# A change to a kernel

A Trainium2 kernel in raw Bass. Each change is traced through the code before it is run; then its result is given, and at the end why.

## The inputs

From the reference program:

~~~python
D_MODEL = 1024
BATCH = 1
SEQ = 512
DEPTH = 1
N_META = 16
D_CONV_GRP = D_MODEL
CONV_WIDTH = 3
CONV_HEADS = 8
SSD_HEADS = 16
SSD_HEAD_DIM = 64
D_SSD = SSD_HEADS * SSD_HEAD_DIM
SSD_GROUPS = 4
D_STATE = 128
SSD_CONV = 4
CHUNK = 128
D_MIX = D_CONV_GRP + D_SSD
SSD_XBC = D_SSD + 2 * SSD_GROUPS * D_STATE
D_IN_PROJ = 3 * D_CONV_GRP + D_SSD + SSD_XBC + SSD_HEADS
N_EXPERTS = 32
TOP_K = 4
D_FF = D_MODEL
SWIGLU_ALPHA = 1.702
SWIGLU_LIMIT = 7.0
MOE_BLOCK = 128
EPS = 1e-5
kernel_name = "hymba_conv_ssd_moe_layer"
_drawn_inputs = setup_inputs
def setup_inputs(seed: int = 0) -> dict:
    key = jax.random.key(seed)
    ks = jax.random.split(key, 24)
    f32 = jnp.float32
    nrm = lambda k, shp, s: jax.random.normal(k, shp, f32) * s
    dt = jnp.exp(jax.random.uniform(ks[9], (DEPTH, SSD_HEADS), f32)
                 * (jnp.log(0.1) - jnp.log(0.001)) + jnp.log(0.001))
    return {
        "x": nrm(ks[0], (BATCH, SEQ, D_MODEL), 1.0),
        "meta_tokens": nrm(ks[1], (N_META, D_MODEL), 1.0),
        "norm_mix_w": 1.0 + nrm(ks[2], (DEPTH, D_MODEL), 0.02),
        "w_in": nrm(ks[3], (DEPTH, D_MODEL, D_IN_PROJ), D_MODEL ** -0.5),
        "conv_short_w": nrm(ks[4], (DEPTH, CONV_WIDTH, D_CONV_GRP), CONV_WIDTH ** -0.5),
        "conv_norm_w": 1.0 + nrm(ks[5], (DEPTH, D_CONV_GRP), 0.02),
        "ssd_conv_w": nrm(ks[6], (DEPTH, SSD_CONV, SSD_XBC), SSD_CONV ** -0.5),
        "ssd_conv_b": nrm(ks[7], (DEPTH, SSD_XBC), 0.01),
        "ssd_dt_bias": dt + jnp.log(-jnp.expm1(-dt)),
        "ssd_a_log": jnp.log(jax.random.uniform(ks[8], (DEPTH, SSD_HEADS), f32, 1.0, 16.0)),
        "ssd_d": 1.0 + nrm(ks[10], (DEPTH, SSD_HEADS), 0.1),
        "ssd_norm_w": 1.0 + nrm(ks[11], (DEPTH, D_SSD), 0.02),
        "w_out": nrm(ks[12], (DEPTH, D_MIX, D_MODEL), D_MIX ** -0.5),
        "norm_ffn_w": 1.0 + nrm(ks[13], (DEPTH, D_MODEL), 0.02),
        "router_w": nrm(ks[14], (DEPTH, D_MODEL, N_EXPERTS), D_MODEL ** -0.5),
        "router_b": nrm(ks[15], (DEPTH, N_EXPERTS), 0.01),
        "w_gate_up": nrm(ks[16], (DEPTH, N_EXPERTS, D_MODEL, 2 * D_FF), D_MODEL ** -0.5),
        "b_gate_up": nrm(ks[17], (DEPTH, N_EXPERTS, 2 * D_FF), 0.01),
        "w_down": nrm(ks[18], (DEPTH, N_EXPERTS, D_FF, D_MODEL), D_FF ** -0.5),
        "b_down": nrm(ks[19], (DEPTH, N_EXPERTS, D_MODEL), 0.01),
        "norm_final_w": 1.0 + nrm(ks[20], (D_MODEL,), 0.02),
    }
def setup_inputs(seed=0):
    import zlib
    import numpy as np
    out = dict(_drawn_inputs(seed))
    spreads = {}
    factors = {'b_gate_up': 8.0, 'b_down': 8.0, 'norm_final_w': 2.946}
    for name, (base, spread) in spreads.items():
        noise = np.random.default_rng([zlib.crc32(name.encode()), seed]).standard_normal(out[name].shape)
        drawn = base * np.exp(spread * noise) if base else spread * noise
        out[name] = __import__('jax').numpy.asarray(drawn.astype(out[name].dtype))
    for name, factor in factors.items():
        out[name] = (out[name] * factor).astype(out[name].dtype)
    return out
~~~

## The kernel

This version passes the check below. Parts that the changes do not touch are left out, as marked.

~~~python
from contextlib import ExitStack
import numpy as np
import concourse.bass as bass
from concourse import mybir
F32 = mybir.dt.float32
F32R = mybir.dt.float32r
BF16 = mybir.dt.bfloat16
I32 = mybir.dt.int32
U32 = mybir.dt.uint32
ALU = mybir.AluOpType
ACT = mybir.ActivationFunctionType
AX_X = mybir.AxisListType.X
ds = bass.ds
P = 128
D = 1024
KC = D // P
META = 16
SEQ = 512
LEN = META + SEQ
TT = SEQ // P
HEADS, HD = 16, 64
GROUPS = 4
PER_GROUP = HEADS // GROUPS
XBC_TILES = 16
EXPERTS, TOPK = 32, 4
EPS = 1e-5
ALPHA, LIMIT = 1.702, 7.0
BLOCK = 96
BLOCKS_MAX = -(-SEQ // BLOCK)
CAPACITY = BLOCKS_MAX * BLOCK
LIST = 2 * EXPERTS
PAD = 4096
# ... lines 33 to 44 stand in the diff
PAR = {}
_n = 0
# ... lines 47 to 51 left out
class Steps:
    def __init__(self, eng, sem):
        self.eng, self.sem, self.before, self.n = eng, sem, 0, 0
    def done(self, ins):
        ins.then_inc(self.sem, 1)
        self.n += 1
    def settled(self):
        self.eng.wait_ge(self.sem, self.before + self.n)
    def enter(self, i, per):
        self.start, self.per = self.before + self.n, per
        self.before, self.n = i * per + self.start, 0
    def leave(self, times):
        assert self.n == self.per, (self.n, self.per)
        self.before, self.n = self.start + self.per * times, 0
def build(nc, xT_d, xrow_d, par_d, wdt_d, win_d, wout_d, rows_d, rw_d, rb_d, moe_d, bgu_d, bd_d, out_d):
    ctx = ExitStack()
    with ctx:
        def sem(name):
            return ctx.enter_context(nc.semaphore(name))
        def sb(name, shape, dt=F32):
            return ctx.enter_context(nc.sbuf_tensor(name, shape, dt))
        acs_d = nc.dram_tensor("acs_scratch", [TT, HEADS, P], F32).ap()
        n2_d = nc.dram_tensor("n2_scratch", [SEQ, D], F32).ap()
        table_d = nc.dram_tensor("slot_table", [EXPERTS * CAPACITY, 2], I32).ap()
# ... lines 76 to 91 stand in the diff
        with nc.sbuf_tensor("reg_tq", [P, 2 * 532 + 2 * LEN], F32) as reg_tq:
            pass
# ... lines 94 to 100 stand in the diff
            if len(shape) == 2:
                v = v.rearrange("p (a b) -> p a b", a=shape[0])
            if len(shape) == 3:
                v = v.rearrange("p (a b c) -> p a b c", a=shape[0], b=shape[1])
            return v
# ... lines 106 to 122 left out
        z_sb = view(reg_v, 0, 2, SEQ)
        sq_odd = view(reg_t, 0, 2, 532)
        score = view(ring, 4 * PIECE, HEADS, P)
# ... lines 126 to 157 stand in the diff
        wdt = sb("wdt", [P, KC * HEADS])
        dtk = sb("dtk", [P, (TT + 1) * 80])
        dec = sb("dec", [P, HEADS])
        ident = sb("ident", [P, P])
# ... lines 162 to 185 left out
        blocks = sb("blocks", [P, 2 * LIST + 6], I32)
        idx_next = sb("idx_next", [P, 2], I32)
# ... lines 188 to 197 stand in the diff
        nh_ready, nl_ready = sem("nh_ready"), sem("nl_ready")
        wh_ready, wl_ready = sem("wh_ready"), sem("wl_ready")
        rs_raw, rs_root = sem("rs_raw"), sem("rs_root")
        tile_done, free_a, free_b = sem("tile_done"), sem("free_a"), sem("free_b")
# ... lines 202 to 212 left out
        yz_ready, group_done, ys_ready = sem("yz_ready"), sem("group_done"), sem("ys_ready")
# ... lines 214 to 217 left out
        n2T_done, n2T_ready, logit_done, top_ready, gate_e, m_ready = (
# ... lines 219 to 233 stand in the diff
        yk_in, o_sum, o_ms, o_ready, out_out = (
# ... lines 235 to 240 left out
        B_TILES, B_USES = 6, 8
        TD_B = XBC_TILES
        TD_C = TD_B + B_USES * TT
        WT_B = XBC_TILES
        WT_C = WT_B + B_TILES * TT
        FREE_C = 1 + XBC_TILES // 2 + 4 * TT
        FREE0 = 1 + XBC_TILES // 2
# ... lines 248 to 260 stand in the diff
            return par[:, ds(PAR[name] + at, n)]
        block = ctx.enter_context(nc.Block())
        @block.sync
        def _(sp):
# ... lines 265 to 268 left out
            sp.dma_start(slot(0)[:, 0:KC * 256], win_d[0]).then_inc(w_in[0], 16)
            sp.dma_start(wdt[:, :], wdt_d).then_inc(par_in, 16)
            sp.dma_start(slot(1)[:, 0:KC * 256], win_d[1]).then_inc(w_in[1], 16)
            sp.dma_start(rw[:, :], rw_d).then_inc(router_in, 16)
            sp.dma_start(rb[:, :], rb_d).then_inc(router_in, 16)
            def hold(sem, value):
                sp.wait_ge(sem, value)
                sp.sem_inc(sp_passed, 1)
            with sp.Fori(1, A_ITER) as i:
                for s in range(2):
                    hold(wl_ready, i * A_TILES - 1 + s)
                    sp.dma_start(slot(s)[:, 0:KC * 256], win_d[ds(2 * i + s, 1)]).then_inc(w_in[s], 16)
# ... lines 281 to 295 left out
            sp.dma_start(acs_d.rearrange("c h l -> h c l"),
                         t2[0:HEADS, META:LEN].rearrange("h (c l) -> h c l", c=TT)).then_inc(acs_out, 16)
# ... lines 298 to 300 left out
            for s in range(4):
                if s < 3:
                    sp.wait_ge(wl_ready, WT_B + B_TILES * (TT - 1) + 4 + s)
                sp.dma_start(slot(s)[:, 0:KC * 256], win_d[8 + 3 * TT + s]).then_inc(w_in[s], 16)
            sp.wait_ge(y_done, TT)
            def wout(r, s):
                sp.dma_start(slot(s)[:, 0:2 * D], wout_d[r]).then_inc(w_in[s], 16)
# ... lines 308 to 312 left out
            sp.wait_ge(y_free, TT)
# ... lines 314 to 326 stand in the diff
                if m + 2 < TT:
                    sp.dma_start(x_res[:, m % 2, :], xrow_d[(m + 2) * P:(m + 3) * P, :]).then_inc(x_res_in[m % 2], 16)
                if m == 2:
                    for n in range(8):
# ... lines 331 to 333 left out
                        else:
                            q = n % SLOTS
                            sp.dma_start(slot(q), moe_d[0, q]).then_inc(w_in[q], 16)
            sp.wait_ge(list_ready, 1)
            sp.dma_start(list_d, more_i[0:EXPERTS, 0:2]).then_inc(list_out, 16)
# ... lines 339 to 364 stand in the diff
                    sp.wait_ge(o_sum, m - 2)
                rows = yk_d[0:DUMP].rearrange("(k t) d -> t k d", k=TOPK)[m * P:(m + 1) * P]
                if 0 < m < TT - 1:
                    sp.dma_start(yk[:, m % 3 * TOPK:(m % 3 + 1) * TOPK, :], rows).then_inc(yk_in[m % 3], 16)
                else:
                    for hf in range(2):
                        sp.dma_start(yk[:, 2 * hf:2 * hf + 2, :], rows[:, 2 * hf:2 * hf + 2, :]
                                     ).then_inc(yk_in[0] if hf == 0 else yk_half[m // (TT - 1)], 16)
# ... lines 373 to 377 left out
        def _(pool):
# ... lines 379 to 409 left out
            def hold(*waits):
                for sem, value in waits:
                    pool.wait_ge(sem, value)
                pool.sem_inc(pool_passed, 1)
# ... lines 414 to 430 left out
            pool.wait_ge(table_out, 16 * TT * TOPK)
            for s in n2_out:
                pool.wait_ge(s, 16 * TT // 2)
            def gather():
                g.indirect_dma_start(out=xg[0:BLOCK, :], out_offset=None, in_=n2_d,
                                     in_offset=bass.IndirectOffsetOnAxis(ap=idx_next[0:BLOCK, 0:1].bitcast(U32), axis=0),
                                     bounds_check=SEQ - 1, oob_is_err=False).then_inc(x_in, 16)
            def scatter():
                g.indirect_dma_start(out=yk_d, in_=y_sb[0:BLOCK, :], in_offset=None,
                                     out_offset=bass.IndirectOffsetOnAxis(ap=idx_prev[0:BLOCK, 1:2].bitcast(U32), axis=0),
                                     bounds_check=DUMP + BLOCK - 1, oob_is_err=False).then_inc(y_out, 16)
            pool.dma_start(idx_next[0:BLOCK, :], table_d[0:BLOCK, :]).then_inc(idx_in, 16)
            pool.wait_ge(idx_in, 16)
# ... lines 444 to 476 stand in the diff
            hold((y_out, n_blocks * 16 + 16))
        @block.scalar
        def _(act):
# ... lines 480 to 489 left out
            for c in range(KC):
                act.wait_ge(norm_ready, c + 1)
                a.copy(n_hi[:, c, :], nT[:, c, :]).then_inc(nh_ready, 1)
            def split(n, done, s, t, here=None):
                if here is not None:
                    act.wait_ge(w_in[s], here)
                if done is not None:
                    act.wait_ge(tile_done, done)
                a.copy(w_hi[:, n % 2, :], slot(s)[:, t * KC * P:(t + 1) * KC * P]).then_inc(wh_ready, 1)
# ... lines 499 to 507 left out
            for c in range(TT + 1):
                lo, hi = (0, META) if c == 0 else (META + (c - 1) * P, META + c * P)
# ... lines 510 to 567 left out
            for k in range(KC):
# ... lines 569 to 583 left out
                if g >= 2:
                    act.wait_ge(ys_ready, 2 * g - 2)
# ... lines 586 to 589 left out
            def root(m):
                act.wait_ge(h2_ready, m + 1)
                a.activation(junk, h2[:, m, :], ACT.Square, accum_out=small[:, m:m + 1]).then_inc(h2_ss, 1)
                act.wait_ge(rs_raw, GROUPS + 1 + m)
                a.activation(small[:, m:m + 1], small[:, m:m + 1], ACT.Sqrt).then_inc(rs_root, 1)
            def route(m):
                act.wait_ge(n2T_done, m + 1)
                act.wait_ge(logit_done, m)
                a.copy(n2T.rearrange("p c t -> p (c t)"),
                       bank[:, 2 * m:2 * m + 2, :].rearrange("p a b -> p (a b)")).then_inc(n2T_ready, 1)
# ... lines 600 to 611 stand in the diff
            route(1)
# ... lines 613 to 658 stand in the diff
                act.wait_ge(o_sum, m + 1)
                a.activation(junk, o_sb[m], ACT.Square, accum_out=small[:, m:m + 1]).then_inc(h2_ss, 1)
# ... lines 661 to 663 left out
        def _(dve):
# ... lines 665 to 667 left out
            def rooted(base=None):
                roots[0] += 1
                dve.wait_ge(rs_root, roots[0] if base is None else base)
# ... lines 671 to 673 left out
            for hf in range(2):
                v.tensor_scalar(t1[:, hf * HALF:(hf + 1) * HALF], pair(hf, 0, HALF), 1.0 / D, EPS, ALU.mult, ALU.add
                                ).then_inc(free[hf], 1)
# ... lines 677 to 708 left out
            for c in range(TT + 1):
                lo, hi = (0, META) if c == 0 else (META + (c - 1) * P, META + c * P)
# ... lines 711 to 737 left out
            v.tensor_tensor(xw[0:META, :, :], bank[0:META, 4:6, :].rearrange("p a (h d) -> p (a h) d", d=HD),
                            dtk[0:META, 32:48].unsqueeze(2).to_broadcast([META, HEADS, HD]), ALU.mult).then_inc(meta_x, 1)
            dve.wait_ge(meta_done, 1)
            v.tensor_copy(state.rearrange("p h d -> p (h d)"),
# ... lines 742 to 749 stand in the diff
                    return i * 4 + FREE0 + n
# ... lines 751 to 756 left out
                def head_norms(i, gated=None):
# ... lines 758 to 763 left out
                    for t in range(2):
                        yc = y_turns[:, ds(i * 2 + t, 1), :].rearrange("p o l -> p (o l)")
                        v.scalar_tensor_tensor(yc, yc, par[:, ds(i * 2 + (t + PAR["conv_norm"] - 2), 1)],
                                               sqb[:, t, 0:SEQ], ALU.mult, ALU.mult).then_inc(yc_ready, 1)
# ... lines 768 to 879 left out
            def choose(m):
# ... lines 881 to 898 left out
                v.tensor_copy(m_bf[:, m * EXPERTS:(m + 1) * EXPERTS], logit).then_inc(m_ready, 1)
# ... lines 900 to 902 left out
                gm = gates[:, m * TOPK:(m + 1) * TOPK]
                steps.done(v.tensor_scalar(gm, gm, small[:, 6:7], None, ALU.mult))
            def place(m):
# ... lines 906 to 908 left out
                steps.done(v.tensor_tensor(picked, onehot[:, m * TOPK:(m + 1) * TOPK, :],
                                           posb[:, m, :].unsqueeze(1).to_broadcast([P, TOPK, EXPERTS]), ALU.mult))
                steps.settled()
                pm = pos_f[:, m * TOPK:(m + 1) * TOPK]
# ... lines 913 to 922 stand in the diff
            place(0)
# ... lines 924 to 951 left out
            for k in range(TOPK):
                for m in range(TT):
# ... lines 954 to 956 left out
                    else:
                        ins = v.scalar_tensor_tensor(gm[:, m, :], onehot[:, c, :], gates[:, c:c + 1], gm[:, m, :],
                                                     ALU.mult, ALU.add)
# ... lines 960 to 1008 stand in the diff
                b = 2 * (m % 2)
                v.tensor_tensor(h2[:, m, :], h2[:, m, :], bank[:, b:b + 2, :].rearrange("p a b -> p (a b)"), ALU.add
# ... lines 1011 to 1038 left out
        def _(pe):
            mm = nc.tensor.matmul
# ... lines 1041 to 1071 left out
            for c in range(TT + 1):
                lo, hi = (0, META) if c == 0 else (META + (c - 1) * P, META + c * P)
# ... lines 1074 to 1089 left out
            with pe.Fori(0, TT) as i:
# ... lines 1091 to 1128 left out
                for t in range(2):
                    pe.wait_ge(sq_ready, i * 2 + (KC + 1 + t))
                    pe.wait_ge(free[t], i * 4 + FREE0 + 3)
                    mm(pair(t, 0, SEQ), ones[:, :], sqb[:, t, 0:SEQ], start=True, stop=True).then_inc(tile_done, 1)
# ... lines 1133 to 1139 left out
            for k in range(KC):
# ... lines 1141 to 1143 left out
                pe.wait_ge(free[k % 2], FREE_C + k // 2)
                for c in range(KC):
# ... lines 1146 to 1154 stand in the diff
            pe.wait_ge(state_ready, TT + 1)
# ... lines 1156 to 1164 left out
            def wout_here(r):
                pe.wait_ge(w_in[WOUT_SLOT[r]], 16 * WOUT_USE[r])
# ... lines 1167 to 1229 left out
            pe.sem_inc(out_done, 1)
# ... lines 1231 to 1233 left out
            def x_transposes(n):
                pe.wait_ge(x_in, n * 16)
                for c in range(KC):
                    ins = nc.tensor.transpose(bank[:, 6 + c // 4, (c % 4) * BLOCK:(c % 4 + 1) * BLOCK],
                                              xg[0:BLOCK, c * P:(c + 1) * P], ident[0:BLOCK, 0:BLOCK])
                ins.then_inc(xtr_done, 1)
            pe.wait_ge(gm_ready, 1)
            for m in range(TT):
                ins = nc.tensor.transpose(bank[0:EXPERTS, 5, m * P:(m + 1) * P], gm[:, m, :], ident[:, :])
            ins.then_inc(gmT_done, 1)
# ... lines 1244 to 1305 stand in the diff
            for m in range(TT):
# ... lines 1307 to 1312 left out
def kernel(**inputs):
# ... lines 1314 to 1334 left out
    w_in = a["w_in"][0]
# ... lines 1336 to 1340 left out
    win = np.stack([tiled(np.concatenate([w_in[:, m:m + P], w_in[:, n:n + P]], axis=1)) for m, n in pairs])
# ... lines 1342 to 1357 stand in the diff
    args = [nc.dram_tensor(k, x.shape, mybir.dt.from_np(x.dtype), kind="ExternalInput").ap() for k, x in arrays.items()]
    out = nc.dram_tensor("out_0", (SEQ, D), F32, kind="ExternalOutput").ap()
# ... lines 1360 to 1362 left out
~~~

## The check

Each version is built for the chip and then run in the instruction-level simulator with its race detector on. The run must end, and the outputs must be finite and agree with the reference within bounds. A version can fail by a data race, a semaphore race, a deadlock, NaN or inf, wrong values, a read of memory that it has not written, or a refusal by the build. The simulator fills memory that was never written with NaN and refuses most reads of bytes that still belong to an earlier tile.

## Change 1, to the kernel above

~~~diff
--- before.py
+++ after.py
@@ -33,12 +33,13 @@
 GU, DN = 8, 4
 PIECE = KC * 256
 PIECES = GU + DN
-BUFFERS = 3
-POOL_PIECES = (5, 10)
-N_POOL = len(POOL_PIECES)
-N_DVE = PIECES - N_POOL
+LANES, LANE = 4, 32
+OWN = 384
+BANK_FF = OWN // 2
+SHARED = 128
+Y_OWN, Y_SHARED = 768, 256
+DUMP = TOPK * SEQ
 FF_HALF = 512
-DUMP = TOPK * SEQ
 SLOTS = 6
 HALF = LEN // 2
 CHALF = (SEQ + 4) // 2
@@ -76,16 +77,19 @@
         list_d = nc.dram_tensor("block_list", [EXPERTS, 2], I32).ap()
         yk_d = nc.dram_tensor("expert_rows", [DUMP + BLOCK, D], F32).ap()
         ring = sb("ring", [P, SLOTS * PIECE])
-        reg_a = sb("reg_a", [P, XBC_TILES * LEN])
+        with nc.sbuf_tensor("reg_a", [P, XBC_TILES * LEN], F32) as reg_a:
+            pass
+        late_a = sb("late_a", [P, 7360])
+        bias_t = sb("bias_t", [P, XBC_TILES * LEN - 7360], F32R)
         with nc.sbuf_tensor("reg_vcs", [P, (2 + 2 * KC) * SEQ], F32) as reg_vcs:
             pass
-        moe_r = sb("moe_r", [P, 3200], F32R)
-        moe_f = sb("moe_f", [P, (2 + 2 * KC) * SEQ - 3200])
+        moe_f = sb("moe_f", [P, 9088])
+        sel = sb("sel", [P, P], F32R)
         reg_v, reg_cs = reg_vcs[:, 0:2 * SEQ], reg_vcs[:, 2 * SEQ:]
-        n_hi = sb("n_hi", [P, KC, LEN], F32R)
-        n_lo = sb("n_lo", [P, KC, LEN], F32R)
-        w_hi = sb("w_hi", [P, 2, KC * P], F32R)
-        w_lo = sb("w_lo", [P, 2, KC * P], F32R)
+        with (nc.sbuf_tensor("n_hi", [P, KC, LEN], F32R) as n_hi, nc.sbuf_tensor("n_lo", [P, KC, LEN], F32R) as n_lo,
+              nc.sbuf_tensor("w_hi", [P, 2, KC * P], F32R) as w_hi, nc.sbuf_tensor("w_lo", [P, 2, KC * P], F32R) as w_lo):
+            pass
+        ring2 = sb("ring2", [P, 2 * KC * LEN + 4 * KC * P])
         reg_k = sb("reg_k", [P, XBC_TILES * P])
         reg_x = sb("reg_x", [P, 2 * D])
         reg_b = sb("reg_b", [P, 2 * D])
@@ -94,7 +98,7 @@
         bias_r = sb("bias_r", [P, 2 * 532 + 2 * LEN], F32R)
         reg_t, reg_q = reg_tq[:, 0:2 * 532], reg_tq[:, 2 * 532:]
         def slot(s):
-            return ring[:, s * PIECE:(s + 1) * PIECE]
+            return ring[:, s * PIECE:(s + 1) * PIECE] if s < SLOTS else ring2[:, (s - SLOTS) * PIECE:(s - SLOTS + 1) * PIECE]
         def view(region, at, *shape):
             n = int(np.prod(shape))
             v = region[:, at:at + n]
@@ -126,32 +130,30 @@
         acs_b = view(ring, 5 * PIECE, HEADS, P)
         pk, t1, t2, t3 = (view(reg_cs, LEN * (KC + n), LEN) for n in range(4))
         pad_tile = view(reg_cs, LEN * (KC + 4), EXPERTS * CAPACITY * 2 // P).bitcast(I32)
-        h2 = view(reg_a, 0, TT, D)
+        h2 = view(late_a, 0, TT, D)
         w_ffn, w_fin = view(reg_k, 0, D), view(reg_k, D, D)
         x_res = view(reg_x, 0, 2, D)
         n2b = view(reg_b, 0, 2, D)
         n2T = view(reg_v, 0, KC, P)
-        junk = view(reg_a, 7360, D)
-        onehot = view(reg_a, 4096, TT * TOPK, EXPERTS)
-        posb = view(reg_a, 4608, TT, EXPERTS)
-        picked = view(reg_a, 4736, TOPK, EXPERTS)
-        logit = view(reg_a, 4864, EXPERTS)
-        flag = view(reg_a, 4928, EXPERTS, BLOCKS_MAX - 1)
-        cum = view(reg_a, 5120, EXPERTS * (BLOCKS_MAX - 1))
-        hit = view(reg_a, 5312, EXPERTS * (BLOCKS_MAX - 1))
-        hit2 = view(reg_a, 5504, EXPERTS * (BLOCKS_MAX - 1))
-        gm = view(reg_a, 5696, TT, EXPERTS)
-        b_down = view(reg_a, 5824, D)
-        gT = view(reg_a, 6848, TT, P)
-        xg = view(moe_f, 0, D)
+        junk = view(late_a, 5824, D)
+        onehot = view(late_a, 4096, TT * TOPK, EXPERTS)
+        posb = view(late_a, 4608, TT, EXPERTS)
+        picked = view(late_a, 4736, TOPK, EXPERTS)
+        logit = view(late_a, 4864, EXPERTS)
+        flag = view(late_a, 4928, EXPERTS, BLOCKS_MAX - 1)
+        cum = view(late_a, 5120, EXPERTS * (BLOCKS_MAX - 1))
+        hit = view(late_a, 5312, EXPERTS * (BLOCKS_MAX - 1))
+        hit2 = view(late_a, 5504, EXPERTS * (BLOCKS_MAX - 1))
+        gm = view(late_a, 5696, TT, EXPERTS)
+        b_down = view(reg_x, 0, D)
+        gT = view(late_a, 6848, TT, P)
+        xg = view(moe_f, 5120, D)
         y_sb = view(moe_f, 1024, D)
-        glu, sig, lin, actv = (view(moe_f, 2048 + n * FF_HALF, FF_HALF) for n in range(4))
-        x_hi, x_lo, act_hi, act_lo = (view(moe_r, n * KC * BLOCK, KC, BLOCK) for n in range(4))
-        sel = view(moe_r, 4 * KC * BLOCK, BLOCK)
-        bias_raw = reg_tq[0:64, 0:2 * D]
-        bias_hl = bias_r[0:64, 0:2 * D]
-        parts = [[t[:, :, :].rearrange("p c l -> p (c l)") for t in pair_] for pair_ in ((n_hi, w_hi), (n_lo, w_lo))]
-        wp_hi, wp_lo = ([part[0][:, 0:2 * D], part[0][:, 2 * D:4 * D], part[1][:, 0:2 * D]] for part in parts)
+        xT = view(moe_f, 2048, KC, BLOCK)
+        actT = [view(moe_f, 2816 + n * OWN, 3, P) for n in range(2)]
+        glu, sig, lin, actv = (view(moe_f, 3584 + n * OWN, 2, BANK_FF) for n in range(4))
+        N_BIAS = 4 * 2 * BANK_FF
+        bias_raw = reg_tq[:, 0:N_BIAS]
         yk = view(ring, 0, 3 * TOPK, D)
         o_sb = [view(r, n * D, D) for r in (reg_b, reg_x) for n in range(2)]
         par = sb("par", [P, PAR_W])
@@ -188,10 +190,11 @@
         idx_now = sb("idx_now", [P, 2], I32)
         idx_prev = sb("idx_prev", [P, 2], I32)
         sel_of = sb("sel_of", [P, EXPERTS])
+        sel_lane = sb("sel_lane", [P, P])
         bank = ctx.enter_context(nc.psum_tensor("bank", [P, 8, 512], F32))
         xT_in = [sem(f"xT_in{n}") for n in range(4)]
         par_in, rows_in, router_in = sem("par_in"), sem("rows_in"), sem("router_in")
-        w_in = [sem(f"w_in{s}") for s in range(SLOTS)]
+        w_in = [sem(f"w_in{s}") for s in range(PIECES)]
         consts = sem("consts")
         table_filled, acs_out, acs_in = sem("table_filled"), sem("acs_out"), sem("acs_in")
         sq_ready, sq_used, norm_ready = sem("sq_ready"), sem("sq_used"), sem("norm_ready")
@@ -219,15 +222,13 @@
             sem("n2T_done"), sem("n2T_ready"), sem("logit_done"), sem("top_ready"), sem("gate_e"), sem("m_ready"))
         rank_done, pos_ready, table_out, list_ready, list_out, list_in = (
             sem("rank_done"), sem("pos_ready"), sem("table_out"), sem("list_ready"), sem("list_out"), sem("list_in"))
-        idx_in, idx_moved, x_in, xtr_done, xh_ready, xT_ready = (
-            sem("idx_in"), sem("idx_moved"), sem("x_in"), sem("xtr_done"), sem("xh_ready"), sem("xT_ready"))
-        sel_base, sel_ready, bias_in, bias_temp, bias_ready = (
-            sem("sel_base"), sem("sel_ready"), sem("bias_in"), sem("bias_temp"), sem("bias_ready"))
-        hi_ready, lo_dve, lo_pool, hi_used, piece_used = (
-            sem("hi_ready"), sem("lo_dve"), sem("lo_pool"), sem("hi_used"), sem("piece_used"))
-        gu_free, glu_ready, sig_ready, act_ready = (
-            sem("gu_free"), sem("glu_ready"), sem("sig_ready"), sem("act_ready"))
-        atr_done, ah_ready, al_ready = sem("atr_done"), sem("ah_ready"), sem("al_ready")
+        idx_in, idx_moved, x_in, xtr_done, xT_ready = (
+            sem("idx_in"), sem("idx_moved"), sem("x_in"), sem("xtr_done"), sem("xT_ready"))
+        sel_ready, bias_in, bias_high, bias_ready = (
+            sem("sel_ready"), sem("bias_in"), sem("bias_high"), sem("bias_ready"))
+        piece_used, gu_free, glu_ready, sig_ready, act_ready = (
+            sem("piece_used"), sem("gu_free"), sem("glu_ready"), sem("sig_ready"), sem("act_ready"))
+        atr_done, actT_ready = sem("atr_done"), sem("actT_ready")
         y_ready, y_out, y_room = sem("y_ready"), sem("y_out"), sem("y_room")
         bd_in, gm_ready, gmT_done, gmT_ready, bias_done, bias_added = (
             sem("bd_in"), sem("gm_ready"), sem("gmT_done"), sem("gmT_ready"), sem("bias_done"), sem("bias_added"))
@@ -248,13 +249,9 @@
         WOUT_SLOT = [4, 5, 0, 1, 2, 3, 4, 5]
         WOUT_USE = [1, 1, 10, 10, 6, 2, 2, 2]
         LAST_TILE = [2, 3, 4, 5, 6, 7, 0, 1]
-        HELD = [11, 11, 6, 2, 2, 2]
+        HELD = [11, 11, 6, 2, 2, 2] + [0] * (PIECES - SLOTS)
         Z_AT = [(0, 0), (1, 0), (0, 1), (1, 1), (2, 0), (2, 1), (3, 0), (3, 1)]
         Z_USE = [9, 9, 5, 1]
-        def dve_count(q):
-            return sum(n not in POOL_PIECES for n in range(q + 1))
-        def pool_count(q):
-            return sum(n in POOL_PIECES for n in range(q + 1))
         def pair(k, hf, n):
             return bank[:, 2 * (k % 2) + hf, 0:n]
         def col(name, at, n=1):
@@ -314,13 +311,14 @@
             sp.dma_start(reg_k[:, :], rows_d).then_inc(rows_in, 16)
             for m in range(2):
                 sp.dma_start(x_res[:, m, :], xrow_d[m * P:(m + 1) * P, :]).then_inc(x_res_in[m], 16)
-            sp.dma_start(b_down[0:EXPERTS, :], bd_d).then_inc(bd_in, 16)
-            sp.wait_ge(ys_ready, 2 * GROUPS)
-            for n in range(2):
-                sp.dma_start(bias_raw[n * EXPERTS:(n + 1) * EXPERTS, :], bgu_d).then_inc(bias_in, 16)
             for r in (6, 7):
                 sp.wait_ge(wout_used, r - 5)
                 wout(r, WOUT_SLOT[r])
+            sp.wait_ge(ys_ready, 2 * GROUPS)
+            sp.dma_start(bias_raw, bgu_d).then_inc(bias_in, 16)
+            sp.wait_ge(tile_done, TD_C + KC)
+            for q in range(SLOTS, PIECES):
+                sp.dma_start(slot(q), moe_d[0, q]).then_inc(w_in[q], 16)
             for m in range(TT):
                 sp.wait_ge(n2_ready, m + 1)
                 sp.dma_start(n2_d[m * P:(m + 1) * P, :], n2b[:, m % 2, :]).then_inc(n2_out[m % 2], 16)
@@ -339,26 +337,20 @@
             sp.wait_ge(list_out, 16)
             sp.dma_start(blocks[0:1, 2 * EXPERTS:2 * LIST],
                          list_d.rearrange("(o q) t -> o (q t)", o=1)).then_inc(list_in, 16)
-            def pieces(j, e, first):
-                for q in range(first, PIECES):
-                    back, before = (j, q - SLOTS) if q >= SLOTS else (j - 1, q + PIECES - SLOTS)
-                    if before in POOL_PIECES:
-                        hold(lo_pool, back * N_POOL + pool_count(before))
-                    else:
-                        hold(lo_dve, back * N_DVE + dve_count(before))
-                    sp.dma_start(slot(q % SLOTS), moe_d[ds(e, 1), q].rearrange("o p w -> (o p) w")
-                                 ).then_inc(w_in[q % SLOTS], 16)
-            pieces(0, 0, SLOTS)
+            def pieces(j, e):
+                for q in range(PIECES):
+                    hold(piece_used, j * PIECES + (q + 2 - PIECES))
+                    sp.dma_start(slot(q), moe_d[ds(e, 1), q].rearrange("o p w -> (o p) w")).then_inc(w_in[q], 16)
             with sp.Fori(1, EXPERTS) as j:
-                pieces(j, j, 0)
+                pieces(j, j)
             sp.wait_ge(list_in, 16)
             n_blocks = sp.value_load(blocks[0:1, 2 * LIST + 4:2 * LIST + 5], min_val=EXPERTS, max_val=LIST - 1)
             with sp.If(n_blocks > EXPERTS):
                 with sp.Fori(EXPERTS, n_blocks) as j:
                     e = sp.value_load(blocks[0:1, ds(2 * j + 1, 1)], min_val=0, max_val=EXPERTS - 1)
-                    pieces(j, e, 0)
-            hold(lo_dve, n_blocks * N_DVE)
-            hold(lo_pool, n_blocks * N_POOL)
+                    pieces(j, e)
+            hold(piece_used, n_blocks * PIECES + 1)
+            sp.dma_start(b_down[0:EXPERTS, :], bd_d).then_inc(bd_in, 16)
             hold(y_out, n_blocks * 16 + 16)
             for m in range(TT):
                 if m >= 3:
@@ -444,33 +436,22 @@
             gather()
             pool.wait_ge(list_in, 16)
             n_blocks = pool.value_load(blocks[0:1, 2 * LIST + 4:2 * LIST + 5], min_val=EXPERTS, max_val=LIST - 1)
-            pool.wait_ge(sel_base, 1)
-            g.tensor_copy(sel[0:64, :], sel_of[0:64, 0:1].to_broadcast([64, BLOCK])).then_inc(sel_ready, 1)
             pool.wait_ge(x_in, 16)
             steps.done(g.tensor_copy(idx_now[0:BLOCK, :], idx_next[0:BLOCK, :]))
             steps.settled()
             pool.sem_inc(y_room, 1)
             with pool.Fori(0, n_blocks) as j:
-                def low(q):
-                    hold((hi_ready, j * PIECES + q + 1), (piece_used, j * PIECES + q + 1))
-                    g.tensor_tensor(wp_lo[q % BUFFERS], slot(q % SLOTS), wp_hi[q % BUFFERS].bitcast(F32), ALU.subtract
-                                    ).then_inc(lo_pool, 1)
                 base = pool.value_load(blocks[0:1, ds(2 * j + 2, 1)], min_val=0, max_val=EXPERTS * CAPACITY - BLOCK)
                 pool.dma_start(idx_next[0:BLOCK, :], table_d[ds(base, BLOCK), :]).then_inc(idx_in, 16)
                 hold((idx_in, j * 16 + 32), (xtr_done, j + 1))
                 gather()
                 hold((y_ready, j + 1))
                 scatter()
-                hold((hi_used, j * PIECES + BUFFERS + 1))
-                e = pool.value_load(blocks[0:1, ds(2 * j + 3, 1)], min_val=0, max_val=EXPERTS - 1)
-                g.tensor_copy(sel[0:64, :], sel_of[0:64, ds(e, 1)].to_broadcast([64, BLOCK])).then_inc(sel_ready, 1)
                 hold((y_out, j * 16 + 16), (x_in, j * 16 + 32))
                 pool.sem_inc(y_room, 1)
                 g.tensor_copy(idx_prev[0:BLOCK, :], idx_now[0:BLOCK, :]).then_inc(idx_moved, 1)
                 hold((idx_moved, j * 2 + 1))
                 g.tensor_copy(idx_now[0:BLOCK, :], idx_next[0:BLOCK, :]).then_inc(idx_moved, 1)
-                for q in POOL_PIECES:
-                    low(q)
                 hold((idx_moved, j * 2 + 2))
             hold((y_ready, n_blocks + 1))
             scatter()
@@ -600,12 +581,21 @@
                 act.wait_ge(top_ready, m + 1)
                 a.activation(gates[:, m * TOPK:(m + 1) * TOPK], top[:, 0:TOPK], ACT.Exp, bias=small[:, 4:5],
                              accum_out=small[:, 5:6]).then_inc(gate_e, 1)
-            act.wait_ge(bias_in, 32)
-            act.wait_ge(piece_used, BUFFERS)
-            a.copy(wp_hi[0][0:64, :], bias_raw).then_inc(bias_temp, 1)
-            act.wait_ge(bias_temp, 1)
-            a.copy(bias_hl[0:EXPERTS, :], wp_hi[0][0:EXPERTS, :].bitcast(F32)).then_inc(bias_ready, 1)
+            act.wait_ge(bias_in, 16)
+            for n in range(LANES):
+                rows = slice(n * EXPERTS, (n + 1) * EXPERTS)
+                if n % 2 == 0:
+                    a.copy(bias_r[rows, 0:N_BIAS], bias_raw[rows, :]).then_inc(bias_ready, 1)
+            def bias_rest(half):
+                cols = slice(half * (N_BIAS // 2), (half + 1) * (N_BIAS // 2))
+                if half:
+                    act.wait_ge(bias_ready, 4)
+                for n in (1, 3):
+                    rows = slice(n * EXPERTS, (n + 1) * EXPERTS)
+                    a.copy(bias_t[rows, 0:N_BIAS // 2], bias_raw[rows, cols]).then_inc(bias_high, 1)
+            bias_rest(0)
             root(0)
+            bias_rest(1)
             root(1)
             route(0)
             root(2)
@@ -613,46 +603,24 @@
             route(2)
             root(3)
             route(3)
-            def x_transposed(n):
-                act.wait_ge(xtr_done, n)
-                a.copy(x_hi.rearrange("p (a c) t -> p a (c t)", a=2), bank[:, 6:8, 0:4 * BLOCK]).then_inc(xh_ready, 1)
-            def y_evict(count):
-                act.wait_ge(piece_used, count * PIECES - PIECES + BUFFERS)
-                act.wait_ge(y_room, count)
-                a.copy(y_sb[0:BLOCK, :], bank[0:BLOCK, 4:6, :].rearrange("p a b -> p (a b)")).then_inc(y_ready, 1)
             act.wait_ge(gmT_done, 1)
             a.copy(gT[0:EXPERTS].rearrange("p m t -> p (m t)"), bank[0:EXPERTS, 5, :]).then_inc(gmT_ready, 1)
-            x_transposed(1)
+            def y_evict(count):
+                act.wait_ge(piece_used, count * PIECES + (1 - PIECES))
+                act.wait_ge(y_room, count)
+                y = bank[:, 4:6, :].rearrange("p a b -> p (a b)")
+                for t in range(3):
+                    a.copy(y_sb[t * LANE:(t + 1) * LANE, Y_OWN:], y[3 * LANE:, t * Y_SHARED:(t + 1) * Y_SHARED])
+                a.copy(y_sb[0:BLOCK, 0:Y_OWN], y[0:BLOCK, 0:Y_OWN]).then_inc(y_ready, 1)
             act.wait_ge(list_in, 16)
             n_blocks = act.value_load(blocks[0:1, 2 * LIST + 4:2 * LIST + 5], min_val=EXPERTS, max_val=LIST - 1)
             with act.Fori(0, n_blocks) as j:
-                def high(q):
-                    act.wait_ge(w_in[q % SLOTS], j * 32 + 16 * (HELD[q % SLOTS] + 1 + q // SLOTS))
-                    act.wait_ge(piece_used, j * PIECES + q + 1)
-                    a.copy(wp_hi[q % BUFFERS], slot(q % SLOTS)).then_inc(hi_ready, 1)
-                def gate(h):
+                y_evict(j + 1)
+                for h in range(2):
                     act.wait_ge(glu_ready, j * 2 + h + 1)
-                    a.activation(sig[0:BLOCK, :], glu[0:BLOCK, :], ACT.Sigmoid, scale=ALPHA).then_inc(sig_ready, 1)
-                def act_transposed(h):
+                    a.activation(sig, glu, ACT.Sigmoid, scale=ALPHA).then_inc(sig_ready, 1)
                     act.wait_ge(atr_done, j * 2 + h + 1)
-                    a.copy(act_hi[:, 4 * h:4 * h + 4, :].rearrange("p c t -> p (c t)"), bank[:, 6 + h, 0:4 * BLOCK]
-                           ).then_inc(ah_ready, 1)
-                high(0)
-                high(1)
-                y_evict(j + 1)
-                for q in range(2, 6):
-                    high(q)
-                gate(0)
-                high(6)
-                high(7)
-                act_transposed(0)
-                high(8)
-                high(9)
-                gate(1)
-                high(10)
-                act_transposed(1)
-                high(11)
-                x_transposed(j + 2)
+                    a.copy(actT[h].rearrange("p c t -> p (c t)"), bank[:, 6 + h, 0:OWN]).then_inc(actT_ready, 1)
             y_evict(n_blocks + 1)
             a.activation(small[:, 7:8], ones[:, 0:1], ACT.Sqrt).then_inc(rs_root, 1)
             for m in range(TT):
@@ -742,8 +710,11 @@
                           bank[:, 4:6, :].rearrange("p a b -> p (a b)")).then_inc(state_ready, 1)
             dve.wait_ge(table_filled, 16)
             dve.wait_ge(consts, 12)
-            v.tensor_tensor(sel_of[0:64, :], ident[0:64, 0:EXPERTS], ident[0:64, EXPERTS:2 * EXPERTS], ALU.add
-                            ).then_inc(sel_base, 1)
+            steps.done(v.tensor_reduce(sel_of[:, :], ident[:, :].rearrange("p (a e) -> p e a", a=LANES), AX_X, ALU.add))
+            steps.done(v.memset(sel_lane[:, :], 0.0))
+            steps.settled()
+            steps.done(v.memset(sel_lane[0:2 * EXPERTS, 0:3 * LANE], 1.0))
+            steps.done(v.memset(sel_lane[2 * EXPERTS:, 3 * LANE:], 1.0))
             with dve.Fori(0, TT) as i:
                 steps.enter(i, 12)
                 def freed(n):
@@ -913,10 +884,16 @@
                 steps.done(v.tensor_reduce(pm, picked, AX_X, ALU.add))
                 steps.settled()
                 v.tensor_copy(pos_i[:, m * TOPK:(m + 1) * TOPK], pm).then_inc(pos_ready, 1)
-            dve.wait_ge(bias_temp, 1)
-            v.tensor_tensor(bias_hl[EXPERTS:64, :], bias_raw[EXPERTS:64, :], wp_hi[0][EXPERTS:64, :].bitcast(F32),
-                            ALU.subtract).then_inc(bias_ready, 1)
+            def bias_low(half):
+                cols = slice(half * (N_BIAS // 2), (half + 1) * (N_BIAS // 2))
+                for n in range(2):
+                    rows = slice((2 * n + 1) * EXPERTS, (2 * n + 2) * EXPERTS)
+                    dve.wait_ge(bias_high, 2 * half + n + 1)
+                    v.tensor_tensor(bias_r[rows, cols], bias_raw[rows, cols], bias_t[rows, 0:N_BIAS // 2].bitcast(F32),
+                                    ALU.subtract).then_inc(bias_ready, 1)
+            bias_low(0)
             residual(0)
+            bias_low(1)
             residual(1)
             choose(0)
             residual(2)
@@ -960,49 +937,36 @@
                 steps.done(ins)
                 steps.settled()
             dve.sem_inc(gm_ready, 1)
-            def x_low(n):
-                dve.wait_ge(xh_ready, n)
-                v.tensor_tensor(x_lo.rearrange("p (a c) t -> p a (c t)", a=2), bank[:, 6:8, 0:4 * BLOCK],
-                                x_hi.rearrange("p (a c) t -> p a (c t)", a=2).bitcast(F32), ALU.subtract
-                                ).then_inc(xT_ready, 1)
+            def choose_bias(e):
+                v.tensor_scalar(sel[:, :], sel_lane[:, :], sel_of[:, ds(e, 1)], None, ALU.mult).then_inc(sel_ready, 1)
+            def x_transposed(n):
+                dve.wait_ge(xtr_done, n)
+                for half in (1, 0):
+                    v.tensor_copy(xT[:, 4 * half:4 * half + 4, :].rearrange("p c t -> p (c t)"),
+                                  bank[:, 6 + half, 0:4 * BLOCK]).then_inc(xT_ready, 1)
             dve.sem_inc(gu_free, 2)
-            x_low(1)
+            steps.settled()
+            choose_bias(0)
+            x_transposed(1)
             dve.wait_ge(list_in, 16)
             n_blocks = dve.value_load(blocks[0:1, 2 * LIST + 4:2 * LIST + 5], min_val=EXPERTS, max_val=LIST - 1)
             with dve.Fori(0, n_blocks) as j:
                 steps.enter(j, 2)
-                def low(q):
-                    dve.wait_ge(hi_ready, j * PIECES + q + 1)
-                    dve.wait_ge(piece_used, j * PIECES + q + 1)
-                    v.tensor_tensor(wp_lo[q % BUFFERS], slot(q % SLOTS), wp_hi[q % BUFFERS].bitcast(F32), ALU.subtract
-                                    ).then_inc(lo_dve, 1)
                 def swiglu(h):
-                    dve.wait_ge(piece_used, j * PIECES + 4 * h + 4 + BUFFERS)
-                    v.tensor_scalar(glu[0:BLOCK, :], bank[0:BLOCK, 2 * h, :], LIMIT, None, ALU.min).then_inc(glu_ready, 1)
-                    v.tensor_scalar(lin[0:BLOCK, :], bank[0:BLOCK, 2 * h + 1, :], -LIMIT, LIMIT, ALU.max, ALU.min
-                                    ).then_inc(gu_free, 1)
+                    dve.wait_ge(piece_used, j * PIECES + 4 * h + 5)
+                    gate, up = (bank[:, 2 * h:2 * h + 2, n * BANK_FF:(n + 1) * BANK_FF] for n in range(2))
+                    v.tensor_scalar(glu, gate, LIMIT, None, ALU.min).then_inc(glu_ready, 1)
+                    v.tensor_scalar(lin, up, -LIMIT, LIMIT, ALU.max, ALU.min).then_inc(gu_free, 1)
                     dve.wait_ge(gu_free, j * 2 + h + 3)
-                    steps.done(v.scalar_tensor_tensor(lin[0:BLOCK, :], lin[0:BLOCK, :], 1.0, glu[0:BLOCK, :],
-                                                      ALU.add, ALU.mult))
+                    steps.done(v.scalar_tensor_tensor(lin, lin, 1.0, glu, ALU.add, ALU.mult))
                     steps.settled()
                     dve.wait_ge(sig_ready, j * 2 + h + 1)
-                    v.tensor_tensor(actv[0:BLOCK, :], lin[0:BLOCK, :], sig[0:BLOCK, :], ALU.mult).then_inc(act_ready, 1)
-                def act_low(h):
-                    dve.wait_ge(ah_ready, j * 2 + h + 1)
-                    v.tensor_tensor(act_lo[:, 4 * h:4 * h + 4, :].rearrange("p c t -> p (c t)"), bank[:, 6 + h, 0:4 * BLOCK],
-                                    act_hi[:, 4 * h:4 * h + 4, :].rearrange("p c t -> p (c t)").bitcast(F32),
-                                    ALU.subtract).then_inc(al_ready, 1)
-                for q in range(5):
-                    low(q)
+                    v.tensor_tensor(actv, lin, sig, ALU.mult).then_inc(act_ready, 1)
                 swiglu(0)
-                low(6)
-                act_low(0)
-                for q in range(7, 10):
-                    low(q)
+                e = dve.value_load(blocks[0:1, ds(2 * j + 3, 1)], min_val=0, max_val=EXPERTS - 1)
+                choose_bias(e)
                 swiglu(1)
-                act_low(1)
-                low(11)
-                x_low(j + 2)
+                x_transposed(j + 2)
                 steps.leave(n_blocks)
             for m in range(TT):
                 dve.wait_ge(bias_done, m + 1)
@@ -1146,9 +1110,6 @@
                     ins = mm3(pair(k, 0, SEQ), k, c, META, SEQ)
                 ins.then_inc(tile_done, 1)
             group_squares(2)
-            pe.wait_ge(tile_done, TD_C + KC)
-            pe.sem_inc(hi_used, BUFFERS)
-            pe.sem_inc(piece_used, BUFFERS)
             pe.wait_ge(free_a, FREE_C + 4)
             pe.wait_ge(free_b, FREE_C + 4)
             pe.wait_ge(y_free, TT)
@@ -1244,62 +1205,71 @@
             pe.wait_ge(list_in, 16)
             n_blocks = pe.value_load(blocks[0:1, 2 * LIST + 4:2 * LIST + 5], min_val=EXPERTS, max_val=LIST - 1)
             x_transposes(1)
-            pe.wait_ge(bias_ready, 2)
+            pe.wait_ge(bias_ready, 6)
+            pe.sem_inc(piece_used, 1)
             with pe.Fori(0, n_blocks) as j:
-                def products(q, x, w, u, stop):
-                    for hf in range(2):
-                        if q < GU:
-                            c, out = q % 4 * 2 + u, bank[0:BLOCK, q // 4 * 2 + hf, :]
-                            first = False
-                        else:
-                            c, out = (q - GU) * 2 + u, bank[0:BLOCK, 4 + hf, :]
-                            first = c == 0 and x is act_hi and w is wp_hi
-                        ins = mm(out, x[:, c, :], w[q % BUFFERS][:, u * D + hf * 512:u * D + (hf + 1) * 512],
-                                 start=first, stop=stop)
+                def gate_up(q, u):
+                    h, c = q // 4, q % 4 * 2 + u
+                    w = slot(q)[:, u * D:(u + 1) * D]
+                    shared = w[:, 2 * OWN:].rearrange("p (g f) -> p g f", g=2)
+                    last = c == KC - 1
+                    for k in range(2):
+                        for t in range(3):
+                            mm(bank[t * LANE:(t + 1) * LANE, 2 * h + k, 0:OWN], xT[:, c, t * LANE:(t + 1) * LANE],
+                               w[:, k * OWN:(k + 1) * OWN], start=False, stop=last, skip_group_check=True)
+                        out = bank[3 * LANE:, 2 * h + k, 0:OWN].rearrange("p (g f) -> p g f", g=2)
+                        for t in range(3):
+                            lo, hi = max(t * SHARED, k * BANK_FF), min((t + 1) * SHARED, (k + 1) * BANK_FF)
+                            if lo < hi:
+                                ins = mm(out[:, :, lo - k * BANK_FF:hi - k * BANK_FF], xT[:, c, t * LANE:(t + 1) * LANE],
+                                         shared[:, :, lo - t * SHARED:hi - t * SHARED], start=False, stop=last,
+                                         skip_group_check=True)
                     return ins
-                def piece(q, between=None):
-                    hi, lo = (x_hi, x_lo) if q < GU else (act_hi, act_lo)
-                    pe.wait_ge(hi_ready, j * PIECES + q + 1)
+                def down(q, u):
+                    h, c = (q - GU) // 2, (q - GU) % 2 * 2 + u
+                    w = slot(q)[:, u * D:(u + 1) * D]
+                    first, last = q == GU and u == 0, q == PIECES - 1 and u == 1
+                    def act(t):
+                        return actT[h][:, c, t * LANE:(t + 1) * LANE] if c < 3 else actT[h][:, t, 3 * LANE:]
+                    for k, (lo, hi) in enumerate(((0, 512), (512, Y_OWN))):
+                        for t in range(3):
+                            mm(bank[t * LANE:(t + 1) * LANE, 4 + k, 0:hi - lo], act(t), w[:, lo:hi],
+                               start=first, stop=last, skip_group_check=True)
+                        for t in ((0, 1), (2,))[k]:
+                            ins = mm(bank[3 * LANE:, 4 + k, t % 2 * Y_SHARED:(t % 2 + 1) * Y_SHARED], act(t), w[:, Y_OWN:],
+                                     start=first and t != 1, stop=last, skip_group_check=True)
+                    return ins
+                def piece(q):
+                    pe.wait_ge(w_in[q], j * 16 + 16 * (HELD[q] + 1))
                     for u in range(2):
-                        products(q, hi, wp_hi, u, False)
-                        ins = products(q, lo, wp_hi, u, False)
-                        if u == 0 and between is not None:
-                            between()
-                    ins.then_inc(hi_used, 1)
-                    if q in POOL_PIECES:
-                        pe.wait_ge(lo_pool, j * N_POOL + pool_count(q))
-                    else:
-                        pe.wait_ge(lo_dve, j * N_DVE + dve_count(q))
-                    for u in range(2):
-                        ins = products(q, hi, wp_lo, u, q in (3, 7, 11) and u == 1)
+                        ins = gate_up(q, u) if q < GU else down(q, u)
                     ins.then_inc(piece_used, 1)
-                    return ins
                 def act_transposes(h):
                     pe.wait_ge(act_ready, j * 2 + h + 1)
-                    for c in range(4):
-                        ins = nc.tensor.transpose(bank[:, 6 + h, c * BLOCK:(c + 1) * BLOCK],
-                                                  actv[0:BLOCK, c * P:(c + 1) * P], ident[0:BLOCK, 0:BLOCK])
+                    for c in range(3):
+                        ins = nc.tensor.transpose(bank[:, 6 + h, c * P:(c + 1) * P],
+                                                  actv.rearrange("p a f -> p (a f)")[:, c * P:(c + 1) * P], ident[:, :])
                     ins.then_inc(atr_done, 1)
-                pe.wait_ge(xT_ready, j + 1)
+                pe.wait_ge(xT_ready, j * 2 + 2)
                 pe.wait_ge(sel_ready, j + 1)
                 pe.wait_ge(gu_free, j * 2 + 2)
                 for b in range(4):
-                    h, hf = b // 2, b % 2
-                    mm(bank[0:BLOCK, b, :], sel[0:64, :], bias_hl[:, hf * D + h * 512:hf * D + (h + 1) * 512],
-                       start=True, stop=False)
-                for q in range(4):
-                    piece(q)
-                for q in range(4, 6):
+                    mm(bank[:, b, 0:OWN], sel[:, :], bias_r[:, b * OWN:(b + 1) * OWN], start=True, stop=False,
+                       skip_group_check=True)
+                for q in range(6):
                     piece(q)
                 act_transposes(0)
-                for q in range(6, 8):
-                    piece(q)
-                pe.wait_ge(al_ready, j * 2 + 1)
+                piece(6)
+                piece(7)
+                pe.wait_ge(actT_ready, j * 2 + 1)
+                x_transposes(j + 2)
+                pe.wait_ge(y_ready, j + 1)
                 piece(8)
-                piece(9, lambda: act_transposes(1))
-                pe.wait_ge(al_ready, j * 2 + 2)
+                pe.wait_ge(xT_ready, j * 2 + 3)
+                act_transposes(1)
+                piece(9)
+                pe.wait_ge(actT_ready, j * 2 + 2)
                 piece(10)
-                x_transposes(j + 2)
                 piece(11)
             pe.wait_ge(gmT_ready, 1)
             pe.wait_ge(bd_in, 16)
@@ -1342,16 +1312,25 @@
     wdt = chunks(w_in[:, 6 * D:6 * D + HEADS]).reshape(P, -1)
     wout = a["w_out"][0].reshape(8, 2, P, D).transpose(0, 2, 1, 3).reshape(8, P, 2 * D)
     rows = np.broadcast_to(np.concatenate([a["norm_ffn_w"][0], a["norm_final_w"]]), (P, 2 * D))
+    def lanes(w):
+        g = w.reshape(w.shape[:-1] + (2, 2, FF_HALF)).swapaxes(-3, -2)
+        parts = [g[..., 0:BANK_FF], g[..., BANK_FF:OWN], g[..., OWN:]]
+        return [x.reshape(x.shape[:-2] + (-1,)) for x in parts]
     moe = np.zeros((EXPERTS, PIECES, P, PIECE), np.float32)
-    wgu = a["w_gate_up"][0].reshape(EXPERTS, 4, 2, P, 2, 2, 512)
-    moe[:, :GU].reshape(EXPERTS, 2, 4, P, 2, 2, 512)[...] = wgu.transpose(0, 5, 1, 3, 2, 4, 6)
+    wgu = np.concatenate(lanes(a["w_gate_up"][0]), axis=-1).reshape(EXPERTS, 4, 2, P, 2, D)
+    moe[:, :GU].reshape(EXPERTS, 2, 4, P, 2, D)[...] = wgu.transpose(0, 4, 1, 3, 2, 5)
     wdn = a["w_down"][0].reshape(EXPERTS, DN, 2, P, D)
     moe[:, GU:].reshape(EXPERTS, DN, P, 2, D)[...] = wdn.transpose(0, 1, 3, 2, 4)
+    own0, own1, shared = lanes(a["b_gate_up"][0])
+    own = np.stack([own0, own1], axis=2).reshape(EXPERTS, -1)
+    turns = np.tile(shared.reshape(EXPERTS, 2, 2, 1, SHARED), (1, 1, 1, 3, 1)).reshape(EXPERTS, 2, 2, 2, BANK_FF)
+    turns = turns.swapaxes(2, 3).reshape(EXPERTS, -1)
+    bgu = np.concatenate([own, own, turns, turns], axis=0)
     arrays = {
         "xT": chunks(tokens.T), "xrow": x, "par": par, "wdt": wdt, "w_in": win, "w_out": wout, "rows": rows,
         "router_w": chunks(a["router_w"][0]).reshape(P, -1),
         "router_b": np.broadcast_to(a["router_b"][0], (P, EXPERTS)), "moe": moe,
-        "b_gate_up": a["b_gate_up"][0], "b_down": a["b_down"][0],
+        "b_gate_up": bgu, "b_down": a["b_down"][0],
     }
     arrays = {f"in_{k}": np.ascontiguousarray(x) for k, x in arrays.items()}
     nc = bacc.Bacc("TRN2", target_bir_lowering=False, num_devices=1)
~~~

### Trace

1. The diff, hunk by hunk.
- Constants: lanes of 32, OWN 384, BANK_FF 192, SHARED 128, Y_OWN 768; BUFFERS and POOL_PIECES go.
- Memory: `late_a` and `bias_t` over `reg_a`; `moe_f` and `sel` over `reg_vcs`; `ring2` over `n_hi`, `n_lo`, `w_hi`, `w_lo`; `slot(s)` for s≥6 in `ring2`; new offsets; `b_down` in `reg_x`; `sel_lane`.
- Semaphores: 12 `w_in`, `bias_high`, `actT_ready`; hi/lo ones removed. `HELD` padded, counters dropped.
- SP: bias load on 128 rows, pieces 6–11 preloaded, reloads by `piece_used`, `b_down` last.
- Pool: selection and `low` removed.
- ACT: bias split, four-copy `y_evict`, shorter loop.
- DVE: `sel_of`, `sel_lane`, `bias_low`, `choose_bias`, `x_transposed`, wide `swiglu`.
- PE: fp32 products by column lanes, new order.
- Host: weight and bias layout.

2. Overlays. `late_a` 7360 + `bias_t` 1088 = 8448 = 16·528. `moe_f` 9088 + `sel` 128 = 9216 = 18·512. `ring2` 2·8·528 + 4·1024 = 12544, and six slots need 12288. The only real growth is `sel_lane`, 512 bytes per partition; the whole total cannot be formed because many tensors are left out. Inside `moe_f`: `y_sb` 1024–2048, `xT` to 2816, `actT` to 3584, four 384-wide tiles to 5120, `xg` to 6144. None overlap, and `n2T` keeps 0–1024. In `late_a`, `gm` ends at 5824, `junk` ends at 6848, `gT` ends at 7360.

3. Is `ring2` overwritten too early? The preload follows `sp.wait_ge(tile_done, TD_C + KC)`, raised by the last `mm3` tile; the removed PE lines used the same count before letting `wp_hi` overlay these bytes. PE needs nothing from SP between the `wout` loads and that point, so moving `wout(6)` and `wout(7)` first makes no cycle: they wait `wout_used` 1 and 2, fed by rows 0 and 1 already loaded.

4. Bias split. `bias_raw` and `bias_r` share bytes. ACT rounds rows 0–31 and 64–95 in place, `bias_ready` 2. `bias_rest(0)` writes `bias_t` on rows 32–63 and 96–127, `bias_high` 1, 2. DVE `bias_low(0)` subtracts in place, `bias_ready` 4. `bias_rest(1)` waits 4 before reusing `bias_t`, then `bias_high` 3, 4, and `bias_low(1)` brings 6, which PE awaits. Can another mix reach 4? DVE cannot add a third before `bias_high` 3, so no. Deadlock? ACT runs rest(0), root(0), rest(1); DVE runs low(0), residual(0), low(1): matching orders. `bias_t` covers the tail of `reg_a`, the last tiles of the scan input; the load behind `bias_in` waits `ys_ready` 8, after all SSD outputs are normalised, as far as the printed names show.

5. Selection. `sel_of[p,e]` sums `ident[p, a*32+e]` over a, giving 1 where p mod 32 = e. `sel_lane` sends rows 0–63 to tokens 0–95 and rows 64–127 to output partitions 96–127. The host stacks `own, own, turns, turns`, so each pair is a high and a low part. `steps.settled()` precedes `choose_bias(0)`. In trip j, `choose_bias(e)` follows the wait for piece 3, later on PE than the bias matmuls that read `sel`. `sel_ready` is j+1 on entry. `blocks` index 2j+3 is the removed Pool load's index.

6. Weight layout. `lanes` gives per half (gate, up) × 192, × 192, × 128, concatenated to 1024; transposing (0,4,1,3,2,5) gives half, piece, P, u, D, matching `q // 4` and `q % 4 * 2 + u`. Shared ranges: bank k=0 takes t=0 at 0–128 and t=1 at 128–192; k=1 takes t=1 at 0–64 and t=2 at 64–192. `turns` repeats the 128 three times and cuts at 192, the same map.

7. Written bits. The bias matmul starts banks 0–3 on all four quadrants, columns 0–383, and every product adds with `start=False`. In `down`, each quadrant starts separately; in quadrant 3 of bank 4, t=0 starts and t=1 does not, on disjoint columns, so it overwrites cleared bits. The Trainium skill's PSUM page gives exactly this: a first matmul clears the bank on the quadrants it writes. Is output at partition 96 legal? The TensorE page lists 0/32/64/96 as column positions. The builder's own check is not printed.

8. Activation map. Flattened `actv` column t·128+x on partition 96+i is token 32t+i, feature 384+x; after transposing, `actT[h][:, t, 96:]` is chunk 3 for that lane, and chunks 0–2 use columns t·32. `w_down` pieces 8, 9 are half 0 and 10, 11 half 1. `y_evict` reads partitions 96–127 at t·256: bank 4 at 0 and 256, bank 5 at 0, as `down` writes.

9. Counts. `piece_used` starts at 1. `swiglu(0)` waits 12j+5, `swiglu(1)` 12j+9. SP at j=1, q=0 waits 2, so piece 0 is done; q=11 waits 13. At j=n−1 the last value is 12n+1, the hold before `b_down`, and the `yk` loads follow the same hold. `w_in[q]` needs 16·(HELD+1)+16j, one load per trip.

10. Trip j on PE: pieces 0–5, `act_transposes(0)` into bank 6, 6, 7, wait `actT_ready` 2j+1, `x_transposes(j+2)` into banks 6, 7. Bank 6 was read by ACT, bank 7 in the prior trip. Then `y_ready` j+1, piece 8, `xT_ready` 2j+3. DVE copies `half` 1 first, so that count means bank 7 is read before `act_transposes(1)` rewrites it. Bank 6 is rewritten only after the next trip's `xT_ready` 2(j+1)+2. `xT` is rewritten after `swiglu(1)` saw piece 7. `actv` is rewritten after piece 7, later on PE than the first transposes.

11. Cycle check: DVE `swiglu(1)` needs piece 7 and `sig_ready`; ACT's second sigmoid needs `atr_done` 2j+1, already issued. Pool needs `xtr_done` j+1 from trip j−1 and `y_ready` j+1 from ACT's start. At the last trip the gather raises `x_in` to 16(n+1), as `x_transposes(n+1)` wants. No loop closes.

12. First `y_evict` reads quadrant 3 of banks 4–5 before any expert output. Is it written? The state copy earlier read `bank[:, 4:6, :]` whole, so yes. Only the fourth copy carries `y_ready`; ScalarE is strict FIFO by the PSUM page, so the earlier three are covered. Skipped gather rows leave old bytes at `xg`, in a region that earlier held the mixer's outputs, whose view is not printed.

13. `b_down` shares `reg_x` with `o_sb[2]`. Its load follows all pieces, long after `x_res` is read. `o_sb[2]` must wait for the last bias matmul; the DVE loop printed waits `bias_done` per m, but the lines writing `o_sb` are left out, so this rests on them following that loop.

14. No printed line fails. The riskiest new access is the transpose reuse of bank 7, closed by `pe.wait_ge(xT_ready, j * 2 + 3)`. Remaining doubt lies in the builder's view of partition 96, total space, and `o_sb[2]` against `b_down`. The forecast is a pass.

Verdict before the run: it passes the check (chance of passing: 80 in 100).

### Result

The version passed the check. It also gave the right result on a Trainium2 chip.

## Why change 1 passed

A near version failed with a data race:

~~~text
RaceCondition: Single-core race (core 0)
READ(ring) without proper synchronization with prior op WRITE(ring) that updates w_in0 to 208, but this READ only waited on w_in0 >= 192. The prior op is SDMA packets on HWDGE queue of SP (qSPDynamicHW) engines 0,1,2,3,4,5,6,7,8,9,10,11,12,13,14,15 (#71 on engine 0).
Prior Instruction I-231 :  SP DMACopy out=[dt.float32@ring_set:[[12288, 128], [1, 2048]], R64[SP_bcreg0_lo:SP_bcreg0_hi]] in=[dt.float32@in_moe_set:R[SP_tmp_229][[2048, 128], [1, 2048]], R64[SP_bcreg0_lo:SP_bcreg0_hi]] queue=qSPDynamicHW mode=Copy oob_is_err=True cce_op=AluOpType.bypass single_packet=False ant_dge_precooked=True  update:S[w_in0]+=16
[cut]
~~~

From that version to this one (the hunks that bear on the fault; 3 others are left out):

~~~diff
--- before.py
+++ after.py
@@ -340,5 +340,5 @@
             def pieces(j, e):
                 for q in range(PIECES):
-                    hold(piece_used, j * PIECES + (q + 1 - PIECES))
+                    hold(piece_used, j * PIECES + (q + 2 - PIECES))
                     sp.dma_start(slot(q), moe_d[ds(e, 1), q].rearrange("o p w -> (o p) w")).then_inc(w_in[q], 16)
             with sp.Fori(1, EXPERTS) as j:
@@ -350,5 +350,5 @@
                     e = sp.value_load(blocks[0:1, ds(2 * j + 1, 1)], min_val=0, max_val=EXPERTS - 1)
                     pieces(j, e)
-            hold(piece_used, n_blocks * PIECES)
+            hold(piece_used, n_blocks * PIECES + 1)
             sp.dma_start(b_down[0:EXPERTS, :], bd_d).then_inc(bd_in, 16)
             hold(y_out, n_blocks * 16 + 16)
@@ -607,5 +607,5 @@
             a.copy(gT[0:EXPERTS].rearrange("p m t -> p (m t)"), bank[0:EXPERTS, 5, :]).then_inc(gmT_ready, 1)
             def y_evict(count):
-                act.wait_ge(piece_used, count * PIECES - PIECES)
+                act.wait_ge(piece_used, count * PIECES + (1 - PIECES))
                 act.wait_ge(y_room, count)
                 y = bank[:, 4:6, :].rearrange("p a b -> p (a b)")
@@ -615,5 +615,4 @@
             act.wait_ge(list_in, 16)
             n_blocks = act.value_load(blocks[0:1, 2 * LIST + 4:2 * LIST + 5], min_val=EXPERTS, max_val=LIST - 1)
-            act.sem_inc(piece_used, 1)
             with act.Fori(0, n_blocks) as j:
                 y_evict(j + 1)
@@ -1206,4 +1207,5 @@
             x_transposes(1)
             pe.wait_ge(bias_ready, 6)
+            pe.sem_inc(piece_used, 1)
             with pe.Fori(0, n_blocks) as j:
                 def gate_up(q, u):
~~~

The easiest place to break was reloading a weight slot while the PE still reads it. `piece_used` carries a bias of 1 from `pe.sem_inc(piece_used, 1)`, and SP must count past it: `hold(piece_used, j * PIECES + (q + 2 - PIECES))`. At j=1, q=0 that waits for 2, so piece 0's last matmul has finished; q=11 waits for 13.

The near version had the same bias, from `act.sem_inc(piece_used, 1)`, but waited `q + 1 - PIECES`. At j=1, q=0 that is 1, met by ACT's increment alone, so nothing held the DMA back for PE's trip 0 read.

The numbers in the message fit. `HELD[0]` is 11, so trip 0 waits for 16·12=192, and the next load of slot 0 raises `w_in0` to 208. The message names I-231 as the write; the reader's id is cut, but its wait of 192 on `w_in0` is the one that PE's `piece(0)` makes in trip 0.

`hold(piece_used, n_blocks * PIECES)` and `count * PIECES - PIECES` in `y_evict` were short by the same 1, so SP's load of `b_down` and the eviction could run before piece 11 finished; no run shows those two (not run). The rule comes from the message and from the code's counts: a wait that guards a consumer's read must not be met by an increment that does not mark that read.

The trace in hindsight. The forecast was right. Step 9 decided it: "`piece_used` starts at 1", then SP waits for 2 at j=1, q=0 and 13 at q=11; the recount agrees. It did not work out `y_evict`'s wait, 12(count−1)+1, which the code makes correct. Step 14 named bank 7 as the riskiest access, where the near run shows the ring reload. Steps 3, 4 and 13 rested partly on left-out lines, and step 12 took strict FIFO as covering the three earlier copies. The result settles, for the check, the doubts over partition 96, total space and `o_sb[2]` against `b_down`. The chip result is given separately.

To carry over. When a semaphore starts with an extra increment, recount every wait on it, here the reload hold, the eviction, `swiglu`'s wait and the final hold, so the extra one never stands in for the consumer's read.
